# A change to a kernel

A Trainium2 kernel in raw Bass. Each change is traced through the code before it is run; then its result is given, and at the end why.

## The inputs

From the reference program:

~~~python
D_MODEL = 1024
BATCH = 1
SEQ = 512
DEPTH = 2
CHUNK = 64
MEM_LEN = 256
N_MIXERS = 2
N_A = (DEPTH + 1) // 2
N_B = DEPTH // 2
D_LRU = D_MODEL // 2
LRU_BLOCKS = 8
LRU_BLK = D_LRU // LRU_BLOCKS
CONV_WIDTH = 4
LRU_C = 8.0
FOX_HEADS = 8
FOX_HD = 64
FOX_WIDTH = FOX_HEADS * FOX_HD
Q_BLOCK = 128
XA_HEADS = 4
XA_HD = 128
XA_WIDTH = XA_HEADS * XA_HD
D_FF = 4 * D_MODEL
EPS = 1e-6
NEG_INF = -1e30
D_RWKV = D_MODEL // 2
HEAD_SIZE = 64
N_HEADS = D_RWKV // HEAD_SIZE
D_DECAY_LORA = max(32, int(round(1.8 * D_MODEL ** 0.5 / 32)) * 32)
D_AAA_LORA = max(32, int(round(1.8 * D_MODEL ** 0.5 / 32)) * 32)
D_MV_LORA = max(32, int(round(0.7 * D_MODEL ** 0.5 / 32)) * 32)
D_GATE_LORA = max(32, int(round(0.6 * D_MODEL ** 0.8 / 32)) * 32)
D_POOL = D_MODEL // 2
POOL_WINDOWS = (2, 4, 8, 16)
N_POOL_GROUPS = len(POOL_WINDOWS)
POOL_GROUP = D_POOL // N_POOL_GROUPS
D_FF_2 = ((8 * D_MODEL // 3 + 255) // 256) * 256
N_IN = N_SHIFT + D_POOL + 2 * D_MODEL
def setup_inputs(seed=0):
    out = dict(first_inputs(seed))
    for name, value in second_inputs(seed + 1).items():
        if name != "x":
            out[name + "_2"] = value
    return out
def setup_inputs(seed=0):
    import zlib
    import numpy as np
    out = dict(_drawn_inputs(seed))
    spreads = {}
    factors = {'norm_mem': 8.0,
     'xa_q_gain': 8.0,
     'xa_k_gain': 8.0,
     'b_rgate': 8.0,
     'b_igate': 8.0,
     'fox_q_gain': 8.0,
     'fox_k_gain': 8.0,
     'norm1_g_2': 3.423,
     'v_down_2': 5.148,
     'mu_v_2': 8.0,
     'w_up_2': 8.0,
     'a0_2': 8.0,
     'a_up_2': 3.713,
     'v0_2': 41.435,
     'v_up_2': 5.525,
     'k_k_2': 35.336,
     'k_a_2': 5.481,
     'r_k_2': 2.855,
     'lnx_g_2': 7.761,
     'lnx_b_2': 64.0,
     'pool_scale_2': 5.754,
     'norm2_g_2': 7.276}
    for name, (base, spread) in spreads.items():
        noise = np.random.default_rng([zlib.crc32(name.encode()), seed]).standard_normal(out[name].shape)
        drawn = base * np.exp(spread * noise) if base else spread * noise
        out[name] = __import__('jax').numpy.asarray(drawn.astype(out[name].dtype))
    for name, factor in factors.items():
        out[name] = (out[name] * factor).astype(out[name].dtype)
    return out
~~~

## The kernel

This version passes the check below. Parts that the changes do not touch are left out, as marked.

~~~python
from contextlib import ExitStack
import concourse.bass as bass
from concourse import mybir
F32 = mybir.dt.float32
F32R = mybir.dt.float32r
ALU = mybir.AluOpType
ACT = mybir.ActivationFunctionType
AX = mybir.AxisListType
P = 128
D = 1024
T = 512
KT = D // P
# ... lines 13 to 68 left out
class Plan:
# ... lines 70 to 110 left out
    def attend(self, name, layer, units):
        for i in range(units + VALUES):
# ... lines 113 to 116 left out
            if layer == 0 and i < units:
                self.block(("memk", "memv")[i // 4], 1, i // 2 % 2, i % 2)
# ... lines 119 to 123 left out
    def walk(self):
# ... lines 125 to 128 left out
        for l in range(2):
            if l == 0:
# ... lines 131 to 140 left out
                self.lin("memk", 0, 2)
# ... lines 142 to 146 left out
                for t in range(4):
                    self.add("rgate", t)
                    self.add("igate", t)
                self.lin("memv", 0, 2)
# ... lines 151 to 179 left out
        for l in range(2):
# ... lines 181 to 204 left out
            for m in range(NT + 1):
                p = m - 1
                if m == NT:
# ... lines 208 to 216 left out
                    self.pair("U", l, p)
                    self.pair("Y", l, p)
                    break
                for n in range(len(LEVELS)):
# ... lines 221 to 244 left out
                    if m and n == 2:
                        self.pair("U", l, p)
# ... lines 247 to 297 left out
    def step(self, ins):
        self.mark(ins)
        self.settle()
    def settle(self):
        self.eng.wait_ge(self.sem, self.n)
def program(nc, d, out):
    plan = Plan()
    J = plan.job
    VEC = vector_rows()
    ctx = ExitStack()
    with ctx:
# ... lines 309 to 365 left out
        mh = sb("mh", [P, KT, T], F32R, e)
        ml = sb("ml", [P, KT, T], F32R, e)
# ... lines 368 to 388 left out
        B = 4 * T
# ... lines 390 to 412 left out
        U = carve(rest, o, 4, T + 3)
        G = carve(rest, o + B + 12, 4, T)
        UC = carve(rest, o + 2 * B + 12, 4, T)
        WR = carve(rest, o + 3 * B + 12, 4, P)
        WI = carve(rest, o + 3 * B + 12 + T, 4, P)
        RB = carve(ho, 0, 4, T)
        IB = carve(ho, B, 4, T)
        DB = carve(ho, 2 * B, 4, T)
# ... lines 421 to 433 left out
        memh, meml = ([x[:, part, :].rearrange("p a (b n) -> p (a b) n", b=2) for part in mem_part] for x in (mh, ml))
# ... lines 435 to 470 left out
        def S(name):
            if name not in made:
                made[name] = ctx.enter_context(nc.semaphore(name))
            return made[name]
# ... lines 475 to 499 left out
        def evacuated(eng, job, more=0):
            eng.wait_ge(bank_read[job % BANKS], job // BANKS + 1 + more)
# ... lines 502 to 543 left out
        def _(sp):
# ... lines 545 to 559 left out
            for l in range(2):
                if l == 0:
# ... lines 562 to 575 left out
                    lin("memk", 0, d["w_mem_kv"][0], 0)
                    lin("gate", 0, w, T)
                    lin("memv", 0, d["w_mem_kv"][0], T)
                    lin("memk", 1, d["w_mem_kv"][1], 0)
                    lin("memv", 1, d["w_mem_kv"][1], T)
# ... lines 581 to 636 left out
        def _(pool):
# ... lines 638 to 652 left out
            q.step(pool.tensor_tensor(cent[:, :], ident[:, :], cent[:, :], ALU.subtract))
# ... lines 654 to 663 left out
                    q.step(pool.memset(invc[:, g, t:t + 1], 1.0 / (t + 1)))
            q.step(pool.memset(keep[:, 0:T:CH], 0.0))
            q.step(pool.affine_select(out=causal, in_=zeros, compare_op=ALU.is_ge, fill=-1e30, base=0,
                                      pattern=[[-1, P]], channel_multiplier=1))
            q.step(pool.memset(tri, 1.0))
            q.step(pool.affine_select(out=tri, in_=tri, compare_op=ALU.is_ge, fill=0.0, base=0,
                                      pattern=[[1, P]], channel_multiplier=-1))
            q.step(pool.memset(pick, 0.0))
            for i in range(4):
                q.step(pool.affine_select(out=pick, in_=pick, compare_op=ALU.not_equal, fill=-1.0, base=-32 * i,
                                          pattern=[[-1, FOX_H]], channel_multiplier=1))
            for i in range(7):
                b = 2 ** i
                m = blockm[:, i, :].rearrange("p (a b) -> p a b", b=b)
                q.step(pool.affine_select(out=m, in_=m, compare_op=ALU.is_ge, fill=0.0, base=0,
                                          pattern=[[-b, P // b], [0, b]], channel_multiplier=1))
                q.step(pool.affine_select(out=m, in_=m, compare_op=ALU.is_ge, fill=0.0, base=b - 1,
                                          pattern=[[b, P // b], [0, b]], channel_multiplier=-1))
            q.step(pool.tensor_tensor(ident2[:, :], ident[:, 0:HD], ident[:, HD:P], ALU.add))
            q.step(pool.affine_select(out=strict, in_=blockm[:, 6, :], compare_op=ALU.is_gt, fill=0.0, base=0,
                                      pattern=[[1, P]], channel_multiplier=-1))
            q.step(pool.affine_select(out=incl[:, :], in_=blockm[:, 6, :], compare_op=ALU.is_ge, fill=0.0, base=0,
                                      pattern=[[1, P]], channel_multiplier=-1))
            q.step(pool.tensor_tensor(strict2[:, :], strict[:, 0:CH], strict[:, CH:P], ALU.add))
            for i in range(6):
                q.step(pool.tensor_tensor(lvl2[:, i, :], blockm[:, i + 1, :], blockm[:, i, :], ALU.subtract))
            for i in range(6):
                q.step(pool.affine_select(out=lvl2[:, i, :], in_=lvl2[:, i, :], compare_op=ALU.is_gt, fill=0.0, base=0,
                                          pattern=[[-1, P]], channel_multiplier=1))
            pool.tensor_tensor(lvl[:, :, :], lvl2[:, :, 0:CH], lvl2[:, :, CH:P], ALU.add).then_inc(s_const, 1)
            q.step(pool.memset(hsum[:, :], 0.0))
            q.step(pool.memset(hsum[0:HD, 0:1], 1.0))
            q.step(pool.memset(hsum[HD:P, 1:2], 1.0))
            q.step(pool.memset(hexp[:, :], 0.0))
            for a in range(0, P, 32):
                q.step(pool.memset(hexp[a:a + 2, HD:P], 1.0))
                q.step(pool.memset(hexp[a:a + 1, HD:P], 0.0))
                q.step(pool.memset(hexp[a:a + 1, 0:HD], 1.0))
            pool.sem_inc(S("head_consts"), 1)
            pool.sem_inc(hid_done, 2)
# ... lines 704 to 717 stand in the diff
                for c in loop(pool, CHUNKS1):
                    for s in range(per):
                        pool.wait_ge(ada_done, 8 * (n0 + s) + 8 + c * (8 * per))
                        pool.dma_start(ada[:, s % 2, :, :], w[:, :, bass.ds(c * (per * ADA_COLS) + s * ADA_COLS, ADA_COLS)])\
                            .then_inc(ada_landed[s % 2], 16)
            def windows(l):
                ready(pool, J["Y", l, NT - 1, 1])
                for t, w in enumerate(WINDOWS):
                    evacuated(pool, J["z", l, t // 2, t % 2, 0])
                    evacuated(pool, J["z", l, t // 2, t % 2, 1])
                    q.step(pool.tensor_copy(pool_sum[:, 0, :].rearrange("p (a b) -> p a b", a=4), Z[t]))
                    cur, step, n = pool_sum[:, 0, :], 1, 1
                    while step < w:
                        nxt = pool_sum[:, n % 2, :]
                        q.step(pool.tensor_tensor(nxt[:, step:T], cur[:, step:T], cur[:, 0:T - step], ALU.add))
                        q.step(pool.tensor_copy(nxt[:, 0:step], cur[:, 0:step]))
                        cur, step, n = nxt, 2 * step, n + 1
                    q.step(pool.tensor_tensor(cur[:, 0:16], cur[:, 0:16], invc[:, t, :], ALU.mult))
                    q.step(pool.tensor_scalar(cur[:, 16:T], cur[:, 16:T], 1.0 / w, None, ALU.mult))
                    pool.tensor_tensor(Z[t], cur.rearrange("p (a b) -> p a b", a=4), Z[t], ALU.subtract).then_inc(S("pooled"), 1)
                    pool.wait_ge(S("pooled"), 4 * l + t + 1)
            for l in range(2):
                ready(pool, J["mod", 1] if l == 0 else J["pool", 0, 3])
                pool.dma_start(WA[0:HD, :], d["w_up_2"][l]).then_inc(s_lora, 16)
                pool.dma_start(WA[HD:P, :], d["a_up_2"][l]).then_inc(s_lora, 16)
                for t in range(4) if l else ():
                    s = slice(t * P, (t + 1) * P)
                    pool.dma_start(VU[value_rows(t), s], d["v_up_2"][0, :, s]).then_inc(s_lora, 16)
                pool.wait_ge(S("decays"), 3 * l + 3)
                pool.wait_ge(S("b_made"), l + 1)
                pool.tensor_tensor(KK, KK, SG, ALU.mult).then_inc(S("keys_decayed"), 1)
                pool.wait_ge(S("bonus_in"), 4 * l + 4)
                pool.tensor_tensor(K2, K2, C2, ALU.mult).then_inc(S("rows_decayed"), 1)
                pool.tensor_tensor(R2, R2, X1, ALU.mult).then_inc(S("rows_decayed"), 1)
                pool.wait_ge(S("keys_decayed"), 2 * l + 2)
                pool.wait_ge(S("rows_decayed"), 2 * l + 2)
                pool.memset(MB, 0.0).then_inc(S("mb_zero"), 1)
                pool.wait_ge(S("values"), l + 1)
                pool.dma_start(GU[:, 0, :], d["g_up_2"][l, 0:P, :]).then_inc(s_lora, 16)
                for t in range(4):
# ... lines 758 to 762 left out
        def _(act):
# ... lines 764 to 796 left out
            def norm_squares(ni, tiles=range(KT)):
                for t in tiles:
# ... lines 799 to 801 left out
                    act.activation(n_sq[:, t % 3, :], xT[:, t, :], ACT.Square).then_inc(S("norm_sq"), 1)
# ... lines 803 to 823 left out
            def squares(sq, tiles):
                for i, x in enumerate(tiles):
                    act.activation(sq[:, i, :], x, ACT.Square).then_inc(S("head_sq"), 1)
# ... lines 827 to 874 left out
            for t in range(NT):
                q.step(act.activation(mem_sq, x_tok[:, t, :], ACT.Square, accum_out=tk[:, 0, t:t + 1]))
            act.wait_ge(s_mem, 16)
            for t in range(MT_):
                q.step(act.activation(mem_sq, mem_tok[:, t, :], ACT.Square, accum_out=tiny[:, 0, t:t + 1]))
# ... lines 880 to 882 left out
            for l in range(2):
# ... lines 884 to 887 left out
                def gate_out(s):
                    for t in (2 * s, 2 * s + 1):
                        evacuated(act, J["gate", 0, t // 2, t % 2])
                        act.activation(G[:, t, :], G[:, t, :], ACT.Gelu_apprx_tanh).then_inc(S("gelu"), 1)
                if l == 0:
                    def slab_of(name, m, s):
                        return plan.slab[name, m, s]
# ... lines 895 to 902 left out
                    evac("xq", 0, lambda t: XQ[:, t, :], [0], high=False)
                    hi(slab_of("memk", 0, 0))
                    for i in range(4):
                        j = J["memT", i]
                        ready(act, j)
                        free(act.activation(memT[:, 2 * i:2 * i + 2, :], bank(j).rearrange("p (a b) -> p a b", a=2), ACT.Copy), j)
                    for i in range(4):
                        evacuated(act, J["memT", i])
                    mem_high(0)
                    evac("xq", 0, lambda t: XQ[:, t, :], [1], high=False)
                    hi(slab_of("memk", 0, 1))
                    evac("memk", 0, lambda t: mK[0][:, t, :], [0], MEM, high=False)
                    hi(slab_of("gate", 0, 0))
                    evac("memk", 0, lambda t: mK[0][:, t, :], [1], MEM, high=False)
                    hi(slab_of("gate", 0, 1))
                    for i in range(4):
                        evacuated(act, J["memk", 0, i // 2, i % 2])
                    squares(m_sq, [mK[0][:, t, :] for t in range(4)])
                    for i in range(4):
                        evacuated(act, J["xq", 0, i // 2, i % 2])
                    squares(x_sq, [XQ[:, t, :] for t in range(4)])
                    j = J["xs", 0]
                    ready(act, j)
                    act.wait_ge(S("x_factor"), 2)
                    for b in range(NT):
                        c = XA_H * b
                        ins = act.activation(xr[:, 0, c:c + XA_H], bank(j)[:, c:c + XA_H], ACT.Sqrt, bias=tk[:, 2, b:b + 1])
                    free(ins, j)
                    roots(m_rs, 0, 0, MEM)
                    hi(slab_of("memv", 0, 0))
                    gate_out(0)
                    mem_high(1)
                    gate_out(1)
                    hi(slab_of("memv", 0, 1))
                    for t in range(4):
                        for dst, name, b in ((RB, "rgate", "b_rgate"), (IB, "igate", "b_igate")):
                            j = J[name, t]
                            ready(act, j)
                            free(act.activation(dst[:, t, :], bank(j), ACT.Sigmoid, bias=V(b, t)), j)
                    act.wait_ge(S("lru_loga"), 4)
# ... lines 943 to 953 stand in the diff
                            j = J["memk", 1, i // 2, i % 2]
                            ready(act, j)
                            free(act.activation(mK[1][:, i, :], bank(j)[:, 0:MEM], ACT.Copy), j)
                        elif i < 8:
                            s, b = i // 2 % 2, i % 2
                            j = J["memv", 1, s, b]
                            ready(act, j)
                            free(act.activation(mV[1][:, b, s * SLAB:(s + 1) * SLAB], bank(j)[:, 0:SLAB], ACT.Copy), j)
                        if i == 1:
                            hi(slab_of("memv", 1, 0))
                        if i == 3:
# ... lines 965 to 973 stand in the diff
                            if b < NT:
                                j, n = J[name, l, s, b], NT * x + b
                                ready(act, j)
                                if n >= 2:
                                    act.wait_ge(S("head_sum"), n - 1)
                                act.activation(sq_tok[:, n % 2, :], bank(j)[:, 0:SLAB], ACT.Square).then_inc(S("token_sq"), 1)
                            if b:
                                n, c = NT * x + b - 1, 8 * (b - 1) + 4 * s
                                act.wait_ge(S("head_sum"), n + 1)
                                act.activation(hn[:, 0, c:c + 4], hn[:, 0, c:c + 4], ACT.Sqrt, scale=1.0 / HD,
                                               bias=tk[:, 2, b - 1:b]).then_inc(S("head_root"), 1)
                    def turned(name, dst, gain):
                        for t in range(4):
                            j = J[name, t]
                            ready(act, j)
                            act.activation(dst[:, t, :], bank(j), ACT.Copy, scale=gain).then_inc(S("turned_hi"), 1)
                    def slab_of(name, s):
                        return plan.slab[name, l, s]
                    hi(slab_of("v", 0))
                    j = J["ms", 2]
                    ready(act, j)
                    free(act.activation(tk[:, 0, :], bank(j)[:, 0:NT], ACT.Sqrt, bias=epst[:, 0:1]), j)
                    act.wait_ge(S("token_factor"), 2)
                    for b in range(NT):
                        j = J["v", l, 1, b]
                        ready(act, j)
                        act.activation(vtok[:, b, SLAB:2 * SLAB], bank(j)[:, 0:SLAB], ACT.Copy, scale=tk[:, 1, b:b + 1])\
                           .then_inc(S("v_out"), 1)
                    hi(slab_of("k", 0))
                    act.wait_ge(S("forget_x"), 1)
                    q.mark(act.activation(fz[:, 1, :], fz[:, 0, :], ACT.Abs))
                    q.settle()
                    act.activation(fz[:, 1, :], fz[:, 1, :], ACT.Exp, scale=-1.0).then_inc(S("forget_exp"), 1)
                    for b in range(NT):
                        j = J["v", l, 0, b]
                        ready(act, j)
                        free(act.activation(vtok[:, b, 0:SLAB], bank(j)[:, 0:SLAB], ACT.Copy, scale=tk[:, 1, b:b + 1]), j)
                    for r in range(3):
                        modulation_row(0, r)
                    hi(slab_of("k", 1))
                    for i in range(4):
                        evacuated(act, J["memk", 1, i // 2, i % 2])
# ... lines 1016 to 1043 left out
                    def fox():
                        for j in range(PAIRS + 4):
# ... lines 1046 to 1063 left out
                            if j >= 4:
                                b, h, t = J["fox_o", l, j - 4], (j - 4) // NT, (j - 4) % NT
                                ready(act, b)
                                act.activation(mh[:, h, t * P:(t + 1) * P], bank(b)[:, 0:P], ACT.Copy).then_inc(S("fox_hi"), 1)
# ... lines 1068 to 1073 left out
                attention("xa", l, 2 * XA_H, 8 * l, xa_parts, lambda i: T,
                          lambda i, p: (mh[:, 4 + i // 2, (i % 2) * MEM:(i % 2 + 1) * MEM], p[:, 0:MEM]),
# ... lines 1076 to 1085 left out
                def mlp1(cc, c):
                    g0 = plan.slab["up", (l, cc), 0]
                    for i in range(8):
# ... lines 1089 to 1100 left out
                        for b in range(2) if i < 4 else ():
                            m, j = 2 * i + b, J["up", (l, cc), i, b]
                            evacuated(act, j, 2 * c)
                            act.activation(mh[:, m, :], f_t[:, m % 2, :], ACT.Square).then_inc(hid_hi, 1)
# ... lines 1105 to 1111 left out
            for l in range(2):
# ... lines 1113 to 1153 left out
                act.activation(X1, KK, ACT.Square).then_inc(S("kk_sq"), 1)
# ... lines 1155 to 1279 left out
                for t in range(4):
                    act.activation(GQ[:, t, :], R2[:, t, :], ACT.Square).then_inc(S("gn_sq"), 1)
# ... lines 1282 to 1289 left out
                for t in range(4):
                    evacuated(act, J["g", l, t])
                    act.activation(mh[:, t, :], R2[:, t, :], ACT.Copy).then_inc(S("ya_hi"), 1)
                for p in range(4):
# ... lines 1294 to 1303 left out
                    for t in range(4) if p == 0 else ():
                        j = J["pool", l, t]
                        ready(act, j)
                        act.activation(mh[:, 4 + t, :], bank(j), ACT.Copy, scale=V("pool_scale_2", 4 * l + t))\
# ... lines 1308 to 1315 left out
                for s in range(5):
# ... lines 1317 to 1320 left out
                    for t in (2 * s - 2, 2 * s - 1) if s else ():
                        x_ready(act, ni, t)
                        act.activation(mh[:, t, :], xT[:, t, :], ACT.Copy, scale=gmod[:, 2 * l + 1, t:t + 1])\
# ... lines 1324 to 1345 left out
                def gated(c, i):
# ... lines 1347 to 1355 left out
                    for b in range(2):
# ... lines 1357 to 1360 left out
                        act.activation(mh[:, m, :], f_v[:, m % 2, :], ACT.Copy).then_inc(hid_hi, 1)
# ... lines 1362 to 1384 left out
        def _(dve):
# ... lines 1386 to 1388 left out
            def f32(x):
                return x.bitcast(F32)
            def lo(g, more=0):
                if g >= len(plan.last):
                    return
                dve.wait_ge(hi_done, g + 1 + more)
                if g == plan.slab["v", 1, 1]:
                    ins = dve.tensor_tensor(wlo_wide, raw_wide, f32(whi_wide), ALU.subtract)
                elif g in latents:
                    if latents[g]:
                        dve.wait_ge(s_vdown, 16)
                    low, x = latent_parts(wlo, raw, g)
                    ins = dve.tensor_tensor(low, x, f32(latent_parts(whi, raw, g)[0]), ALU.subtract)
                else:
                    ins = dve.tensor_tensor(wlo[:, g % 2, :, :], raw[:, g % 2, :, :], f32(whi[:, g % 2, :, :]), ALU.subtract)
                ins.then_inc(raw_used, 1)
# ... lines 1405 to 1423 left out
            def norm_apply(ni, gain, shift=None, between=None, factor=n_rstd):
                for t in range(KT + 1):
# ... lines 1426 to 1432 left out
                    if t >= 1:
                        s = t - 1
                        dve.wait_ge(S("norm_hi"), 8 * ni + s + 1)
                        if shift:
                            b = mod[:, shift[0], shift[1] + s:shift[1] + s + 1]
                            dve.scalar_tensor_tensor(hl[:, s, :], n_val[:, s % 3, :], b, f32(hh[:, s, :]),
                                                     ALU.add, ALU.subtract).then_inc(S("norm_lo"), 1)
                        else:
                            dve.tensor_tensor(hl[:, s, :], n_val[:, s % 3, :], f32(hh[:, s, :]), ALU.subtract)\
                               .then_inc(S("norm_lo"), 1)
            def raw_lo(ni, gain, tiles):
                for t in tiles:
                    dve.wait_ge(S("norm_hi"), 8 * ni + t + 1)
                    dve.scalar_tensor_tensor(hl[:, t, :], xT[:, t, :], gain(t), f32(hh[:, t, :]), ALU.mult, ALU.subtract)\
# ... lines 1447 to 1475 left out
            def adaln(l):
# ... lines 1477 to 1488 left out
                q.mark(dve.tensor_tensor(shc[:, l, :, 1], mod[:, l, 24:32], f32(shc[:, l, :, 0]), ALU.subtract))
                q.mark(dve.tensor_tensor(shc[:, l, :, 2], mod[:, l, 24:32], mod[:, l, 24:32], ALU.subtract))
                q.settle()
            def attention(name, l, units, base, width, factor, o, between=None, fill=None):
                for i in range(units + STORE):
# ... lines 1494 to 1515 left out
                    if u >= 0:
# ... lines 1517 to 1519 left out
                        free(dve.tensor_tensor(low, src, f32(high), ALU.subtract), j)
# ... lines 1521 to 1559 left out
            q.mark(dve.memset(U[:, :, 0:3], 0.0))
# ... lines 1561 to 1568 left out
            for l in range(2):
                def mem_low(m):
                    for t in range(KT):
                        dve.wait_ge(S("mem_hi"), 8 * m + t + 1)
                        dve.scalar_tensor_tensor(meml[m][:, t, :], memT[:, t, :], V("norm_mem", 8 * m + t),
                                                 f32(memh[m][:, t, :]), ALU.mult, ALU.subtract).then_inc(S("mem_lo"), 1)
# ... lines 1575 to 1580 left out
                if l == 0:
                    def slab_of(name, m, s):
                        return plan.slab[name, m, s]
# ... lines 1584 to 1590 left out
                    scaled("u", 0, lambda t: U[:, t, 3:T + 3])
                    lo(slab_of("xq", 0, 1))
                    scaled("u", 1, lambda t: U[:, t, 3:T + 3])
# ... lines 1594 to 1600 left out
                    q.mark(dve.tensor_copy(upto[:, :], tri))
                    q.mark(dve.tensor_copy(minus[:, :], pick))
                    dve.tensor_copy(oner[:, :], ones[:, 0:1]).then_inc(S("rounded_consts"), 1)
                    q.mark(dve.tensor_tensor(gqk[:, :], vec[:, VEC["xa_q_gain"][0]:VEC["xa_q_gain"][0] + 2],
                                             vec[:, VEC["xa_k_gain"][0]:VEC["xa_k_gain"][0] + 2], ALU.mult))
                    q.settle()
                    def conv(s):
                        ts = (2 * s, 2 * s + 1)
                        for t in ts:
                            evacuated(dve, J["u", 0, t // 2, t % 2])
                            q.mark(dve.tensor_scalar(UC[:, t, :], U[:, t, 0:T], V("conv_w", t), V("conv_b", t), ALU.mult, ALU.add))
                        for j in range(1, 4):
                            q.settle()
                            for t in ts:
                                ins = dve.scalar_tensor_tensor(UC[:, t, :], U[:, t, j:j + T], V("conv_w", 4 * j + t),
                                                               UC[:, t, :], ALU.mult, ALU.add)
                                if j < 3:
                                    q.mark(ins)
                                else:
                                    ins.then_inc(S("conv"), 1)
                    conv(0)
                    lo(slab_of("memk", 0, 0))
                    mem_low(0)
                    j = J["bf", 0]
                    ready(dve, j)
                    free(dve.tensor_copy(bfb[:, :], bank(j)[:, 0:FOX_H]), j)
                    conv(1)
                    lo(slab_of("memk", 0, 1))
                    dve.wait_ge(S("lam_exp"), 1)
                    softplus_tail(tiny[:, 4, 0:4], tiny[:, 3, 0:4], tiny[:, 5, 0:4], tiny[:, 6, 0:4], tiny[:, 7, 0:4], nsp[:, :], -8.0)
                    lo(slab_of("gate", 0, 0))
                    lo(slab_of("gate", 0, 1))
                    scaled("gate", 0, lambda t: G[:, t, :])
                    query_factors()
                    for t in range(4):
                        head_norm(m_rs, 0, 0, t, mem_tiles(t), MEM)
                    lo(slab_of("memv", 0, 0))
                    mem_low(1)
                    scaled("gate", 1, lambda t: G[:, t, :])
                    lo(slab_of("memv", 0, 1))
                    for t in range(4):
# ... lines 1642 to 1667 stand in the diff
                            if b < NT:
                                n, c = NT * x + b, 8 * b + 4 * s
                                dve.wait_ge(S("token_sq"), n + 1)
                                dve.tensor_reduce(hn[:, 0, c:c + 4], sq_tok[:, n % 2, :].rearrange("p (h d) -> p h d", h=4),
                                                  AX.X, ALU.add).then_inc(S("head_sum"), 1)
                            if b:
                                n, c, j = NT * x + b - 1, 8 * (b - 1) + 4 * s, J[name, l, s, b - 1]
                                dve.wait_ge(S("head_root"), n + 1)
                                q.step(dve.reciprocal(hn[:, 1, c:c + 4], hn[:, 0, c:c + 4]))
                                f = hn[:, 1, c:c + 4].rearrange("p (h a) -> p h a", a=1).to_broadcast([P, 4, HD])
                                free(dve.tensor_tensor(dst[:, b - 1, s * SLAB:(s + 1) * SLAB].rearrange("p (h d) -> p h d", h=4),
                                                       bank(j)[:, 0:SLAB].rearrange("p (h d) -> p h d", h=4), f, ALU.mult), j)
                    def turned(name, first, high, low, gain):
                        for t in range(4):
                            j = J[name, t]
                            dve.wait_ge(S("turned_hi"), first + t + 1)
                            free(dve.scalar_tensor_tensor(low[:, t, :], bank(j), gain, f32(high[:, t, :]),
                                                          ALU.mult, ALU.subtract), j)
                    def slab_of(name, s):
                        return plan.slab[name, l, s]
                    evacuated(dve, J["ms", 2])
                    dve.reciprocal(tk[:, 1, :], tk[:, 0, :]).then_inc(S("token_factor"), 1)
                    dve.scalar_tensor_tensor(tk[:, 2, :], tk[:, 0, :], EPS, tk[:, 0, :], ALU.mult, ALU.mult)\
                       .then_inc(S("token_factor"), 1)
                    lo(slab_of("v", 0))
                    dve.wait_ge(S("token_factor"), 2)
                    for b in range(NT):
                        j = J["v", l, 1, b]
                        dve.wait_ge(S("v_out"), b + 1)
                        c = FOX_H * b
                        ins = dve.scalar_tensor_tensor(fz[:, 2, c:c + FOX_H], bank(j)[:, SLAB:WIDE], tk[:, 1, b:b + 1], bfb[:, :],
                                                       ALU.mult, ALU.add)
                        free(ins, j)
                    for b in range(NT):
                        evacuated(dve, J["v", l, 1, b])
                    dve.tensor_scalar(fz[:, 0, :], fz[:, 2, :], -1.0, None, ALU.mult).then_inc(S("forget_x"), 1)
                    lo(slab_of("k", 0))
                    q.mark(dve.tensor_tensor(cr[:, :], keep[:, :], keep[:, :], ALU.subtract))
                    q.settle()
                    dve.sem_inc(S("decay_zero"), 1)
                    dve.wait_ge(S("forget_exp"), 1)
                    softplus_tail(fz[:, 0, :], fz[:, 1, :], fz[:, 2, :], fz[:, 3, :], fz[:, 4, :], fz[:, 5, :], -1.0)
                    q.step(dve.tensor_copy(lf[:, 0, :], fz[:, 5, :]))
                    dve.tensor_tensor(lf[:, 1, :], fz[:, 5, :], f32(lf[:, 0, :]), ALU.subtract).then_inc(S("log_forget"), 1)
# ... lines 1712 to 1724 left out
                    q.mark(dve.tensor_tensor(cr[32:32 + FOX_H, :], bank(j)[0:FOX_H, :], f32(cr[0:FOX_H, :]), ALU.subtract))
                    free(dve.tensor_tensor(cr[96:96 + FOX_H, :], bank(j)[0:FOX_H, :], f32(cr[0:FOX_H, :]), ALU.subtract), j)
# ... lines 1727 to 1730 left out
                    def fox():
                        for j in range(PAIRS + 4):
# ... lines 1733 to 1747 left out
                            if j >= 4:
                                b, h, t = J["fox_o", l, j - 4], (j - 4) // NT, (j - 4) % NT
                                dve.wait_ge(S("fox_hi"), j - 3)
                                free(dve.tensor_tensor(ml[:, h, t * P:(t + 1) * P], bank(b)[:, 0:P],
                                                       f32(mh[:, h, t * P:(t + 1) * P]), ALU.subtract), b)
                def xa_o(i, p):
                    at = (slice(0, P), 4 + i // 2, slice((i % 2) * MEM, (i % 2 + 1) * MEM))
                    return ml[at], mh[at], p[:, 0:MEM]
# ... lines 1756 to 1777 left out
                def mlp1(cc, c):
                    g0, n0, a0 = plan.slab["up", (l, cc), 0], 32 * l + 8 * cc, 256 * l + 64 * cc + 16
                    for i in range(8):
# ... lines 1781 to 1796 left out
                        for b in range(2):
                            if i < 4:
# ... lines 1799 to 1807 left out
                                dve.tensor_tensor(ml[:, m, :], f_v[:, m % 2, :], f32(mh[:, m, :]), ALU.subtract)\
# ... lines 1809 to 1824 left out
            for l in range(2):
# ... lines 1826 to 1854 left out
                dve.tensor_tensor(SG, C2, SG, ALU.subtract).then_inc(S("cum_decay"), 1)
# ... lines 1856 to 1883 left out
                def keys_scaled():
                    for t in range(4):
                        q.mark(dve.tensor_scalar(X2[:, t, :], X2[:, t, :], 1.0, V("k_a_2", 4 * l + t), ALU.subtract, ALU.mult))
# ... lines 1887 to 1928 left out
                def inverse_start(m):
# ... lines 1930 to 1933 left out
                    for i in range(2):
                        evacuated(dve, J["L", l, m, i])
                        dve.tensor_tensor(MM[m % 2][:, i, :, :], bc(ident2[:, :]), T1[:, i, :, :], ALU.subtract)\
# ... lines 1937 to 1942 left out
                def level_right(m, n):
                    for i in range(2):
                        j = J["MLM", l, m, n, i]
                        ready(dve, j)
                        free(dve.tensor_tensor(MM[m % 2][:, i, :, :], MM[m % 2][:, i, :, :], pc4(j), ALU.subtract), j)
                def state_factors(m):
                    for c in state_chunks(m):
# ... lines 1950 to 1952 left out
                        dve.tensor_tensor(GS[:, c, :, :], bc(ident2[:, :]), p[:, 0, :, :], ALU.subtract)\
                           .then_inc(S("gs_made"), 1)
                def values_new(m):
                    for i in range(2):
                        j = J["U", l, m, i]
                        ready(dve, j)
                        free(dve.tensor_tensor(NU[:, 4 * i:4 * i + 4, :], WU[:, 4 * i:4 * i + 4, HD:P],
                                               bank(j)[:, 0:4 * HD].rearrange("p (j n) -> p j n", j=4), ALU.subtract), j)
                inverse_start(0)
                for m in range(NT):
# ... lines 1963 to 1979 left out
                    if m == 0:
                        before_part("v2", 1, 1, V("mu_shift_2", m0 + 11), v_dst[:, 3, :])
                        evacuated(dve, J["v2", l, 1, 1])
                        if l:
                            q.mark(dve.tensor_tensor(V2, V2, VD, ALU.subtract))
# ... lines 1985 to 2035 left out
                for t in range(4):
                    dve.wait_ge(S("ya_hi"), 4 * l + t + 1)
                    dve.tensor_tensor(ml[:, t, :], R2[:, t, :], f32(mh[:, t, :]), ALU.subtract).then_inc(S("ya_lo"), 1)
                for p in range(4):
# ... lines 2040 to 2043 left out
                    for t in range(4) if p == 0 else ():
                        j = J["pool", l, t]
                        dve.wait_ge(S("yb_hi"), 4 * l + t + 1)
                        free(dve.scalar_tensor_tensor(ml[:, 4 + t, :], bank(j), V("pool_scale_2", 4 * l + t),
                                                      f32(mh[:, 4 + t, :]), ALU.mult, ALU.subtract), j)
# ... lines 2049 to 2059 left out
                for t in range(KT):
                    dve.wait_ge(S("mixed_hi"), 8 * l + t + 1)
                    dve.tensor_tensor(hl[:, t, :], mixed[t], f32(hh[:, t, :]), ALU.subtract).then_inc(S("mixed_lo"), 1)
                ni = 5 + 2 * l
                def raw_gated(t):
                    dve.wait_ge(S("raw_hi"), 8 * l + t + 1)
                    dve.scalar_tensor_tensor(ml[:, t, :], xT[:, t, :], gmod[:, 2 * l + 1, t:t + 1], f32(mh[:, t, :]),
                                             ALU.mult, ALU.subtract).then_inc(S("raw_lo"), 1)
# ... lines 2068 to 2101 left out
                def gated(c, i):
# ... lines 2103 to 2124 left out
                    for b in range(2):
                        m, j = 2 * i + b, J["fu", (l, c, i), 0, b]
                        dve.wait_ge(hid_hi, n0 + m + 1)
                        dve.tensor_tensor(ml[:, m, :], f_v[:, m % 2, :], f32(mh[:, m, :]), ALU.subtract).then_inc(hid_done, 1)
# ... lines 2129 to 2148 left out
        def _(pe):
# ... lines 2150 to 2300 left out
            h, y = (hh, hl), (mh, ml)
            for l in range(2):
                mem_operand = list(zip(memh, meml))
                if l == 0:
# ... lines 2305 to 2330 left out
                    for s in range(2):
                        linear("memk", 0, s, mem_operand[0], n=MEM)
# ... lines 2333 to 2343 left out
                    for t in range(4):
                        for name, w in (("rgate", WR), ("igate", WI)):
                            p = start(name, t)
                            done(pe.matmul(p, w[:, t, :], UC[:, t, :], start=True, stop=True))
                    for s in range(2):
                        linear_tokens("memv", 0, s, mem_operand[0], MT_)
                    def memory_beside(i):
                        if i == 0:
                            pe.wait_ge(S("mem_lo"), 16)
                        if i < 4:
                            linear("memk", 1, i // 2, mem_operand[1], n=MEM, only=i % 2)
                        else:
                            linear_tokens("memv", 1, i // 2 % 2, mem_operand[1], MT_, only=i % 2)
# ... lines 2357 to 2435 left out
                            for i in range(2):
                                c = (2 * h + i) * HD
                                ins = pe.matmul(p[half[i], 0:P], vtok[:, k, c:c + HD], f_a[:, (2 * j + i) % 4, k * P:(k + 1) * P],
                                                start=(k == 0), stop=(k == t))
                        done(ins)
                    def fox():
                        for t in range(4):
                            evacuated(pe, J["qT", t])
                        evacuated(pe, J["cum", 0])
                        for j in range(PAIRS + 3):
                            if j < PAIRS:
                                fox_scores(j)
                            if 2 <= j < PAIRS + 2:
                                fox_turn(j - 2, 0)
                                fox_turn(j - 2, 1)
                            if j >= 3:
                                fox_values(j - 3)
                pe.wait_ge(S("head_done"), 4 + 4 * l)
                def xa_scores(i, p):
                    for s in range(2):
                        t = 2 * (i % 2) + s
                        ins = pe.matmul(p[:, s * MEM:(s + 1) * MEM], XQ[:, i // 2, t * P:(t + 1) * P], mK[l][:, i // 2, :],
                                        start=True, stop=True)
                    return ins
                def xa_turn(i, p):
                    for k in range(MT_):
                        for s in range(2):
                            ins = pe.transpose(p[:, k * MEM + s * P:k * MEM + (s + 1) * P],
                                               a_p[:, i % RING, s * MEM + k * P:s * MEM + (k + 1) * P], ident[:, :])
                    return ins
                def xa_values(i, p):
                    for k in range(MT_):
                        ins = pe.matmul(p[:, 0:MEM], mV[l][:, k, (i // 2) * P:(i // 2 + 1) * P],
                                        a_t[:, i % RING, k * MEM:(k + 1) * MEM], start=(k == 0), stop=(k == MT_ - 1))
                    return ins
                attention("xa", l, 2 * XA_H, 8 * l, xa_scores, xa_turn, xa_values,
                          (lambda: turned("qT", qn, "q")) if l else None, None if l else memory_beside)
                if l:
                    fox()
                def mixer_out(k):
# ... lines 2476 to 2482 stand in the diff
                    linear("wo", l, s, y, before=mixer_out if s == 0 else None, first=4 * l)
                def mlp1(cc, c):
                    n0 = 32 * l + 8 * cc
                    for s in range(4):
                        linear("up", (l, cc), s, h, before=normed(2 * l + 1) if (cc, s) == (0, 0) else None, c=c, slabs=8, jobs=16)
                        if (cc, s) == (0, 0):
                            mean_square(2 * l + 1)
                    for s in range(4):
                        linear("down", (l, cc), s, y, c=c, slabs=8, jobs=16,
                               before=(lambda k: pe.wait_ge(hid_done, n0 + k + 3 + 8 * c)) if s == 0 else None)
                mlp1(0, 0)
                for c in loop(pe, CHUNKS1 - 2):
                    mlp1(1, c)
                todo[0] += 16 * (CHUNKS1 - 3)
                mlp1(CHUNKS1 - 1, 0)
            for l in range(2):
                if l == 0:
                    modulation_rows(1)
                mean_square_tokens(4 + 2 * l)
                if l == 0:
                    modulation_turned(1, 0, ahead("mod", 1))
                factor_rows(4 + 2 * l, l + 1)
                if l == 0:
                    p = start("mod", 1)
                    modulation_turned(1, 1, p)
                    done(modulation_turned(1, 2, p))
                linear("lat", l, 0, h, before=normed(4 + 2 * l))
                linear("gl1", l, 0, h, blocks=1)
                linear("k2", l, 0, h)
                small = 128 * l + (32 if l == 0 else 96)
                pe.wait_ge(s_lora, small)
                pe.wait_ge(S("decay_latent"), l + 1)
                for t in range(4):
                    p = start("lw", l, t)
                    done(pe.matmul(p, WA[0:HD, t * P:(t + 1) * P], LA[0:HD, :], start=True, stop=True))
                    p = start("la", l, t)
                    done(pe.matmul(p, WA[HD:P, t * P:(t + 1) * P], LA[HD:P, :], start=True, stop=True))
                for t in range(4) if l else ():
                    a = value_rows(t)
                    p = start("lv", l, t)
# ... lines 2523 to 2690 left out
                def values_new(m):
                    evacuated(pe, J["WT", l, m])
                    pe.wait_ge(S("state"), (4 * NT - 2) * l + 4 * m + 2)
                    p = [start("U", l, m, i) for i in range(2)]
# ... lines 2695 to 2702 left out
                def outputs(m):
                    for i in range(2):
                        evacuated(pe, J["U", l, m, i])
# ... lines 2706 to 2799 left out
                for b in range(4):
# ... lines 2801 to 2808 left out
                    linear("pb", (l, b), 0, (mh[:, 4:8, :], ml[:, 4:8, :]), K=4,
# ... lines 2810 to 2886 left out
~~~

## The check

Each version is built for the chip and then run in the instruction-level simulator with its race detector on. The run must end, and the outputs must be finite and agree with the reference within bounds. A version can fail by a data race, a semaphore race, a deadlock, NaN or inf, wrong values, a read of memory that it has not written, or a refusal by the build. The simulator fills memory that was never written with NaN and refuses most reads of bytes that still belong to an earlier tile. The race detector takes semaphore waits and drains, with what follows from them, as order. Queue order serves between TensorE's matmuls and transposes, except in the row-tile case below; on another engine it does not order a compute instruction's write after an earlier compute instruction's read, whatever the distance. It also counts as data races, when nothing orders them, two engines on one PSUM bank and 32-partition quadrant, reads included; two matmuls from different row tiles of one tiling mode into one bank and quadrant; and two Pool instructions in which different Q7 cores both read or both write the same 16 partitions, the cores being counted from each operand's start partition. A wait on an engine's compute instruction covers its earlier compute instructions. Most reads of SBUF or PSUM bytes last written under another tensor's name are refused, padding included.

## Change 1, to the kernel above

~~~diff
--- before.py
+++ after.py
@@ -704,14 +704,6 @@
             pool.sem_inc(ada_done, 16)
             per = N_MOD // ADA_COLS // CHUNKS1
             for l in range(2):
-                if l == 0:
-                    pool.wait_ge(S("lru_a"), 1)
-                    pool.tensor_tensor(DB, RB, RB, ALU.mult).then_inc(S("lru_a2"), 1)
-                    evacuated(pool, J["igate", 3])
-                    pool.tensor_tensor(IB, IB, UC, ALU.mult).then_inc(S("lru_iu"), 1)
-                    pool.wait_ge(S("lru_scan"), 4)
-                    pool.wait_ge(S("gelu"), 4)
-                    pool.tensor_tensor(UC, UC, G, ALU.mult).then_inc(S("lru_y"), 1)
                 ready(pool, J["wo", l, 0, 1])
                 w = d["ada_w_2"][l].rearrange("(k p) n -> p k n", p=P)
                 n0 = l * CHUNKS1 * per
@@ -943,11 +935,13 @@
                     act.activation(U[:, :, 0:T], RB, ACT.Tanh, scale=-1.0).then_inc(S("lru_tanh"), 1)
                     act.wait_ge(S("lru_tanh"), 1)
                     act.activation(RB, RB, ACT.Exp).then_inc(S("lru_a"), 1)
+                    act.wait_ge(S("lru_a"), 1)
+                    act.activation(DB, RB, ACT.Square).then_inc(S("lru_a2"), 1)
                     evac_tokens("memv", 0, mV[0], MT_, [0], high=False)
                     hi(slab_of("memk", 1, 0))
                     evac_tokens("memv", 0, mV[0], MT_, [1], high=False)
                     hi(slab_of("memk", 1, 1))
-                    act.wait_ge(S("lru_1ma2"), 1)
+                    act.wait_ge(S("lru_1ma2"), 4)
                     act.activation(U[:, :, 0:T], U[:, :, 0:T], ACT.Sqrt).then_inc(S("lru_root"), 1)
                     def beside_units(i):
                         if i < 4:
@@ -965,9 +959,10 @@
                             hi(slab_of("memv", 1, 1))
                         if i == 5:
                             hi(slab_of("wo", 0, 0))
-                        if i == 8:
-                            act.wait_ge(S("lru_y"), 1)
-                            act.activation(mh[:, 0:4, :], UC, ACT.Copy).then_inc(S("lru_hi"), 1)
+                        if 6 <= i < 10:
+                            t = i - 6
+                            act.wait_ge(S("lru_y"), t + 1)
+                            act.activation(mh[:, t, :], UC[:, t, :], ACT.Copy).then_inc(S("lru_hi"), 1)
                 else:
                     def token_heads(name, s, x):
                         for b in range(NT + 1):
@@ -1642,26 +1637,37 @@
                         evacuated(dve, J["rgate", t])
                         dve.tensor_scalar(RB[:, t, :], RB[:, t, :], nsp[:, t:t + 1], None, ALU.mult).then_inc(S("lru_loga"), 1)
                     lo(slab_of("memk", 1, 0))
+                    evacuated(dve, J["igate", 3])
+                    dve.tensor_tensor(IB, IB, UC, ALU.mult).then_inc(S("lru_iu"), 1)
                     dve.wait_ge(S("lru_a2"), 1)
-                    dve.scalar_tensor_tensor(U[:, :, 0:T], DB, 1.0, U[:, :, 0:T], ALU.add, ALU.mult).then_inc(S("lru_1ma2"), 1)
-                    lo(slab_of("memk", 1, 1))
+                    for t in range(4):
+                        dve.scalar_tensor_tensor(U[:, t, 0:T], DB[:, t, :], 1.0, U[:, t, 0:T], ALU.add, ALU.mult)\
+                           .then_inc(S("lru_1ma2"), 1)
                     def beside_units(i):
                         if i == 0:
+                            lo(slab_of("memk", 1, 1))
+                        if i == 1:
+                            lo(slab_of("memv", 1, 0))
+                        if 1 <= i < 5:
+                            t = i - 1
                             dve.wait_ge(S("lru_root"), 1)
                             dve.wait_ge(S("lru_iu"), 1)
-                            q.step(dve.tensor_tensor(IB, IB, U[:, :, 0:T], ALU.mult))
-                        if i == 1:
-                            lo(slab_of("memv", 1, 0))
-                        for t in (i - 2, i - 1) if i in (2, 4) else ():
+                            q.step(dve.tensor_tensor(IB[:, t, :], IB[:, t, :], U[:, t, 0:T], ALU.mult))
                             dve.tensor_tensor_scan(UC[:, t, :], RB[:, t, :], IB[:, t, :], 0.0, ALU.mult, ALU.add)\
                                .then_inc(S("lru_scan"), 1)
+                        if 5 <= i < 9:
+                            t = i - 5
+                            dve.wait_ge(S("lru_scan"), t + 1)
+                            dve.wait_ge(S("gelu"), 4)
+                            dve.tensor_tensor(UC[:, t, :], UC[:, t, :], G[:, t, :], ALU.mult).then_inc(S("lru_y"), 1)
                         if i == 3:
                             lo(slab_of("memv", 1, 1))
                         if i == 5:
                             lo(slab_of("wo", 0, 0))
-                        if i == 8:
-                            dve.wait_ge(S("lru_hi"), 1)
-                            dve.tensor_tensor(ml[:, 0:4, :], UC, f32(mh[:, 0:4, :]), ALU.subtract).then_inc(S("lru_lo"), 1)
+                        if 7 <= i < 11:
+                            t = i - 7
+                            dve.wait_ge(S("lru_hi"), t + 1)
+                            dve.tensor_tensor(ml[:, t, :], UC[:, t, :], f32(mh[:, t, :]), ALU.subtract).then_inc(S("lru_lo"), 1)
                 else:
                     def token_heads(name, s, x, dst):
                         for b in range(NT + 1):
@@ -2476,7 +2482,7 @@
                     if k >= 4:
                         evacuated(pe, J["xa_o", l, 2 * (k - 4) + 1])
                     elif l == 0:
-                        pe.wait_ge(S("lru_lo"), 1)
+                        pe.wait_ge(S("lru_lo"), k + 1)
                     else:
                         evacuated(pe, J["fox_o", l, NT * (k + 1) - 1])
                 for s in range(4):
~~~

### Trace

1. Hunks in order.
- Pool: the `lru_a`/`igate`/`lru_scan`/`gelu` block goes. It did `DB=RB*RB`, `IB*=UC`, `UC*=G`.
- ACT before attention: Square of `RB` into `DB` (`lru_a2`); the `lru_1ma2` threshold goes 1 to 4.
- ACT `beside_units`: one copy of `UC` into `mh[:, 0:4, :]` at i=8 becomes four, `mh[:, t, :]` at i=6..9 (`lru_hi` 1 to 4).
- DVE: takes `IB*UC` (`lru_iu`); the `U` product is split in four; `lo(memk 1,1)` moves into i=0; scans at i=1..4; `UC*G` at i=5..8 (`lru_y` 1 to 4); the `ml[:, t, :]` writes at i=7..10 (`lru_lo` 1 to 4).
- PE: `mixer_out` waits `lru_lo` k+1.

2. Waits lost on Pool. Removed: `lru_a` 1, `igate` 3 evacuated, `lru_scan` 4, `gelu` 4. Does the following `ada` DMA lose order? It is behind `ready(pool, J["wo", l, 0, 1])`. The `wo` slab runs `mixer_out(k)` on PE; k=0..3 there wait `lru_lo` 1..4, and `lru_lo` 4 is the last DVE instruction of the chain. DVE's wait for `lru_hi` brings in ACT's reads of `UC`. Pool needs nothing further from the removed block.

3. ACT Square. `act.wait_ge(S("lru_a"), 1)` follows the Exp that increments it, so the read of `RB` is settled. `DB` is `carve(ho, 2 * B, 4, T)`, and the old Pool write stood behind the same `lru_a` value. Square of a is a·a, so the value is unchanged; both operands are SBUF float32 for a ScalarE activation.

4. DVE `IB*UC`. Who wrote the operands? `evacuated(dve, J["igate", 3])` is met by the ACT sigmoid's `free`, which covers ACT's earlier sigmoids and thus all of `IB`. `UC` came from DVE's own conv. PE's gate matmuls read `UC`, and igate 3 evacuated means they ended; the PE wait on conv is in lines left out, but the old Pool multiply rested on that same chain. Can DVE block ACT here? ACT's igate sigmoids precede `act.wait_ge(S("lru_loga"), 4)` and need nothing DVE does later, so no cycle.

5. `lru_1ma2`. Four instructions on disjoint `U[:, t, 0:T]`; `lru_a2` covers the earlier Tanh and the Square on ACT. ACT waits 4, takes the root of all of `U`, and signals `lru_root`. Between these ACT runs `hi(memk 1,1)`, whose raw buffer was freed by `lo(memv 0,1)`, two slabs earlier, already issued by DVE. Moving `lo(memk 1,1)` to i=0 still precedes PE's use: `memory_beside(2)` is its first reader. That hunk forms no cycle in the printed lines.

6. Scans. At i=1, t=0: DVE waits `lru_root` 1 and `lru_iu` 1, multiplies `IB[:, 0, :]` inside `q.step`, which settles, then scans into `UC[:, 0, :]`. i=4 does t=3. At i=5 `lru_scan` 1 and `gelu` 4 precede `UC[:, 0, :] * G[:, 0, :]`; at i=8 `lru_scan` 4 precedes t=3. `RB` was written by Exp, before Square, covered by `lru_a2`. The Trainium skill says that the Vector drain does not make a same-engine read after write safe, but each such pair here has a semaphore wait.

7. Cross waits of ACT and DVE. ACT i=6 waits `lru_y` 1 (DVE i=5); DVE i=7 waits `lru_hi` 1 (ACT i=6); ACT i=9 waits `lru_y` 4 (DVE i=8); DVE i=10 waits `lru_hi` 4 (ACT i=9). Each points at an earlier trip, so no cycle arises between these. DVE loops `range(units + STORE)` with units 8; `STORE` is left out, and i=10 needs it to be 3 or more. The printed lines do not settle that.

8. Are the bytes of `mh[:, 0:4, :]` free at i=6, where they used to be written at i=8? `memh, meml` are views of `mh` and `ml`: `x[:, part, :].rearrange("p a (b n) -> p (a b) n", b=2)`. One memory is 8 tiles of 256 columns, which is 4 tiles of 512, so the two parts are two halves of `mh`. The definition of `mem_part` is left out. Can the printed lines decide which half is memory 1?
- PE's `memory_beside(i)` reads `mem_operand[1]` for i=0..7, with `linear_tokens("memv", 1, ...)` at i=4..7.
- The attention stores go to `mh[:, 4 + i // 2, ...]`, from unit 0 on, within the same pipeline. If memory 1 sat in tiles 4..7, those stores would land in it while PE still read it, a few trips in.
- The passing version wrote tiles 0..3 only at i=8, just after the last memory job.

So memory 1 lies in tiles 0..3 and memory 0 in tiles 4..7. Tile 0 of `mh` then holds K tiles 0 and 1 of memory 1, which every `memv` job reads.

9. Trip i=6 on ACT: `j = J["memv", 1, s, b]` with s=6//2%2=1, b=0; `ready(act, j)` shows that this job has ended. Then t=0: `act.wait_ge(S("lru_y"), 1)` and a write of `mh[:, 0, :]`. The next job, s=1, b=1, is issued by PE in `memory_beside(7)` and reads `memh[1]` tiles 0 and 1, the bytes just written. Does anything order that read before the write? `lru_y` 1 comes from DVE at i=5, whose multiply depends on scan and gelu, not on memv job 7. `ready` at i=6 names job 6 only. The attention lines of ACT are partly left out, but at trip 6 they would have to wait on a PE job after `memory_beside(7)`, and that is the next trip's work.

10. Trip i=7 on ACT first does `ready(act, J["memv", 1, 1, 1])`, after which all memory reads are done; t=1..3 are therefore safe. Only tile 0 is exposed. At i=7 DVE writes `ml[:, 0, :]` after `lru_hi` 1, which comes from ACT at i=6 and carries no wait for job 7, so `meml[1]` has the same exposure. In the other direction, no wait on PE before job 7 names `lru_hi` or covers a later ACT instruction, so neither order is enforced.

11. PE `mixer_out`: `lru_lo` k+1 covers `ml[:, k, :]`, and through `lru_hi`, `mh[:, k, :]`. The thresholds match the increments.

12. Weighing. The arithmetic and the semaphore counts agree, and the unseen `STORE` is a lesser doubt. The certain fault is the write of `mh[:, 0, :]` at i=6, unordered with PE's read for the last memv job of memory 1. If the write lands first, `mV[1]` would also be wrong, but the race detector should report the unordered pair first. The forecast is a data race.

Verdict before the run: it fails with a data race (chance of passing: 8 in 100).

### Result

The version failed with a data race.

~~~text
RaceCondition: Single-core race (core 0)
READ(mh) without proper synchronization with prior op WRITE(mh) which is Activation instruction #141, but this READ is only synchronized with Activation instructions through #135.
Prior Instruction I-1433 : ACT Activation wait:S[lru_y]>=1 out=[dt.float32r@mh_set:[[4096, 128], [1, 512]]] in=[dt.float32@rest_set+10252:[[16384, 128], [1, 512]], 0, 1, 0] func=ActivationFunctionType.Copy  update:S[lru_hi]++1
Current Instruction I-9969 :  PE Matmult wait:S[bank_read3]>=9 out=[dt.float32@psum_set+1536:[[4096, 128], [1, 256]]] in=[dt.float32r@whi_set+2112:[[4160, 128], [1, 256]], dt.float32r@mh_set+128:[[4096, 128], [1, 128]]] start_tensor_calc=True stop_tensor_calc=False tile_size=(128, 128) tile_position=(0, 0) 
~~~

## Trying a fix

Step 9 found it. The `WRITE(mh)` with `lru_y` >= 1 is tile 0's copy at i=6; the PE read at `mh_set+128` lies in the same tile. Step 10's `ml` exposure is the twin. Both tile-0 writes must follow `ready(act, J["memv", 1, 1, 1])`, already present at i=7.

~~~diff
--- before.py
+++ after.py
@@ -960,6 +960,5 @@
                         if i == 5:
                             hi(slab_of("wo", 0, 0))
-                        if 6 <= i < 10:
-                            t = i - 6
+                        for t in (0, 1) if i == 7 else (i - 6,) if i in (8, 9) else ():
                             act.wait_ge(S("lru_y"), t + 1)
                             act.activation(mh[:, t, :], UC[:, t, :], ACT.Copy).then_inc(S("lru_hi"), 1)
@@ -1665,6 +1664,5 @@
                         if i == 5:
                             lo(slab_of("wo", 0, 0))
-                        if 7 <= i < 11:
-                            t = i - 7
+                        for t in (0, 1) if i == 8 else (i - 7,) if i in (9, 10) else ():
                             dve.wait_ge(S("lru_hi"), t + 1)
                             dve.tensor_tensor(ml[:, t, :], UC[:, t, :], f32(mh[:, t, :]), ALU.subtract).then_inc(S("lru_lo"), 1)
~~~

ACT now writes tile 0 behind `ready` for the last memory job, and `lru_hi` carries that order to DVE's `ml` write at i=8. Each semaphore still reaches 4. ACT at i=7 needs `lru_y` 2 from DVE i=6, and DVE at i=8 needs `lru_hi` 2 from ACT i=7, so cross waits still point to earlier trips. The last trips stay 9 and 10; the unseen `STORE` remains the main risk, with a likely small chance of another hidden race. Chance of passing: 83 in 100.

The patched version passed the check.

The run confirms that the patch cures the race on tile 0; the patched version was not run on a chip. Tile 0's copy and its `ml` write each move one trip later, and the rest of the change stays. The patch was not run without its `ml` hunk, which looks unneeded against the race: with the copy behind trip 7's `ready`, an `ml` write at i=7 would inherit the order through `lru_hi`. DVE would then wait for ACT within one trip, and whether that is free of a cycle rests on attention lines that are left out.

## Why change 1 failed

The engines run in parallel and synchronize only through semaphores, as the Trainium skill's overview page says, so ACT's write needed a chain of waits from PE's read. `lru_y` says that the new data is there; it says nothing about PE's last read of the old bytes.

In the passing kernel the copy stood at `i == 8`, after trip 7's `ready(act, j)` on the last memv job, and the `ml` write waited for that copy.

A chip would be harmed: if the write lands first, the matmul multiplies LRU output instead of memory and `mV[1]` is wrong.

The trace in hindsight. The forecast was right. Steps 8 and 9 decided it. Step 8 inferred the layout because `mem_part` is left out; the message's read at `mh_set+128` settles it. Step 9 argued past attention lines that are left out, and the message agrees that no order stood there. Step 10's matching exposure of `ml[:, 0, :]` at trip 7 never showed in a run, as the check stopped first, and it rests on DVE's attention lines, some of which are left out; the patched version does not have it. The doubt of step 7 is settled by the pass: the patched version still issues its last `ml` write at i=10, so `STORE` is at least 3.

To carry over. When a write is moved to an earlier trip of a pipelined loop, list every view of its buffer and find which trip's wait shows that the last reader of those bytes has ended. A wait on the new data's producer does not by itself free the destination; where the producer is a compute instruction, it does so if that last reader is an earlier compute instruction of the producer's engine or the producer's own waits already cover it.
